# Two-layer modulated transformer: mixed attention branches, dense FFN, then mixture of experts

A Trainium2 kernel in raw Bass, and a series of changes to it. Each change is traced through the code, then its result is given.

Each engine runs its own instruction stream, and counted semaphores are the only order between engines. Weights arrive by DMA into rings; the scalar engine makes a rounded high part, the vector engine subtracts it for the low part, and the tensor engine multiplies with both. Eight PSUM banks are handed out in the sequence that `psum_order` lists, every eighth use falling to the same bank, with `bank_full` raised by the tensor engine and `bank_free` by whichever engine reads the result. In attention, each unit passes through scores, a maximum on the vector engine, `ACT.Exp` into a small ring `prob`, a division there by the vector engine, PE transposes copied to `pT`, and a value product for every four units. Most modulation columns are computed on the vector engine between other work, ahead of the norms that use them.

## The inputs

The reference program's inputs, by name, type and shape:

~~~text
x: float32 [1, 256, 1024]
c: float32 [1, 1024]
ctx: float32 [1, 256, 1024]
c_ctx: float32 [1024]
w_mod: float32 [2, 1024, 6144]
b_mod: float32 [2, 6144]
norm1_g: float32 [2, 1024]
norm2_g: float32 [2, 1024]
w_in: float32 [2, 1024, 5888]
w_br_fourier: float32 [2, 256, 1024]
conv_dw: float32 [2, 31, 256]
conv_b: float32 [2, 256]
conv_norm_g: float32 [2, 256]
w_br_conv: float32 [2, 256, 1024]
pool_w: float32 [2, 4, 64, 64]
pool_scale: float32 [2, 256]
w_br_pool: float32 [2, 256, 1024]
q_norm_g: float32 [2, 64]
k_norm_g: float32 [2, 64]
w_br_attn: float32 [2, 512, 1024]
w_out: float32 [2, 1024, 1024]
ffn_w1: float32 [1, 1024, 2816]
ffn_w3: float32 [1, 1024, 2816]
ffn_w2: float32 [1, 2816, 1024]
moe_router: float32 [1, 1024, 8]
moe_w1: float32 [1, 8, 1024, 3584]
moe_w3: float32 [1, 8, 1024, 3584]
moe_w2: float32 [1, 8, 3584, 1024]
~~~

## The kernel

This version passes the check below. Parts that the changes do not touch are left out, as marked.

~~~python
from contextlib import ExitStack
import numpy as np
import concourse.bass as bass
from concourse import mybir
F32 = mybir.dt.float32
F32R = mybir.dt.float32r
I32 = mybir.dt.int32
ALU = mybir.AluOpType
ACT = mybir.ActivationFunctionType
AX = mybir.AxisListType.X
P = 128
DEPTH, D, LAT, CTX = 2, 1024, 256, 256
T = LAT + CTX
KD = D // P
GRID_W = 64
EPS = 1e-6
HD = 64
NH, NKV = 8, 2
CONV_K = 31
HALO = CONV_K // 2
PADT = LAT + 2 * HALO
WINDOWS = (2, 4, 8, 16)
F_TILES = 2816 // P
E, FE_TILES = 8, 3584 // P
SLOTS = P
BRANCH_ORDER = (0, 2, 3, 1)
BRANCH_K = (2, 2, 2, 4)
BLOCK_KV, BLOCK_Q, BLOCK_FC, BLOCK_GP, BLOCK_BRANCH, BLOCK_OUT, N_BLOCKS = 0, 1, 3, 5, 7, 23, 27
BLOCK_LEN = [KD * 256] * BLOCK_BRANCH + [(KD + BRANCH_K[i]) * 256 for i in BRANCH_ORDER for _ in range(4)] \
    + [KD * 256] * 4
SLOT_LEN = max(BLOCK_LEN)
RING = 3
TILE_RING = 3
MOD_FIRST = 2 * KD
MOD_LATER = 6 * KD - MOD_FIRST
MOD_EXTRA = 4
MOD_RING = 2
MOE_UNROLL = 4
MOE_TURNS = FE_TILES // MOE_UNROLL
CHUNK = 3 * D
BEFORE = {"ffn_y_free": 1, "scatter_free": 1, "moe_up_full": 2, "moe_down_full": 4, "moe_split": 4, "sums_read": 1}
COLS = {}
# ... lines 43 to 47 left out
VEC_LEN = _at
CONST = {}
_at = 0
for _name, _n in (("ones", P), ("eps", 1), ("ident", P), ("heads", P), ("rot", P), ("dup0", P), ("dup1", P), ("chan_cos", P),
                  ("chan_sin", P), ("pair", 2), ("below", P), ("iota", P), ("iota8", 8), ("seq", 2 * 512),
                  ("cos", LAT), ("sin", LAT)):
    CONST[_name] = (_at, _at + _n)
    _at += _n
CONST_LEN = _at
POOL_LEN = 2 * 2 * 512
LOGITS, EQUAL, FIRST, REST, SECOND, MASK, COMB, RANK, TOP, GAP, ODDS, WEIGHT = range(12)
LAG = 3
def attention_units(layer):
    return [(s, g, qt, j) for s in range(2 - layer) for g in range(NKV) for qt in range(2) for j in range(4)]
def psum_order(layer):
    streams = range(2 - layer)
    order = ["norm1", "k", "v"] + [f"q{t}" for t in range(4)]
    order += ["F0", "F1", "ca0", "ca1"]
    order += [f"heads{t}" for t in range(5)]
    order += ["cg0", "cg1", "P0", "P1", "vtok"]
    order += [f"rot{t}" for t in range(5)]
    order += [f"Y{s}{c}" for s in streams for c in range(2)] + [f"Z{s}{c}" for s in streams for c in range(2)]
    order += [f"f{s}{c}" for s in streams for c in range(2)] + [f"p{s}{c}" for s in streams for c in range(2)]
    order += ["dup0", "dup1"]
    n = len(attention_units(layer))
    for u in range(n + LAG + 1):
        if u < n:
            order.append(f"S{u}")
        if LAG <= u < n + LAG:
            order.append(f"T{u - LAG}")
        if u > LAG and (u - LAG - 1) % 4 == 3:
            order.append(f"V{(u - LAG - 1) // 4}")
    for i in BRANCH_ORDER:
        if i == 1:
            order.append("convnorm")
        for j in range(KD):
            order += [f"gate{i}{j}", f"branch{i}{j}"]
    order += [f"out{j}" for j in range(KD - 1)]
    return order + [f"out{KD - 1}", "norm2"]
TILES = [("k", BLOCK_KV, 0), ("v", BLOCK_KV, 1)] + [(f"q{t}", BLOCK_Q + t // 2, t % 2) for t in range(4)] \
    + [(name, BLOCK_FC + t // 2, t % 2) for t, name in enumerate(("F0", "F1", "ca0", "ca1"))] \
    + [(name, BLOCK_GP + t // 2, t % 2) for t, name in enumerate(("cg0", "cg1", "P0", "P1"))] \
    + [(f"gate{i}{j}", BLOCK_BRANCH + 4 * b + j // 2, j % 2) for b, i in enumerate(BRANCH_ORDER) for j in range(KD)]
H_BEFORE = {(0, "norm1"): 0, (0, "norm2"): 2 * KD, (1, "norm1"): 4 * KD, (1, "norm2"): 6 * KD}
NORMS = list(H_BEFORE)
LAST_GATE = TILES[-1][0]
TILE_NO = {name: n for n, (name, _, _) in enumerate(TILES)}
def build(nc, xT_in, consts_in, pool_in, vec_in, cond_in, rows_in, router_in, first_in, mod_in, attn_in, ffn13_in, ffn2_in, moe_in, out):
    with ExitStack() as ctx:
        def sb(name, shape, dt=F32):
            return ctx.enter_context(nc.sbuf_tensor(name, shape, dt))
        sems = {}
        def S(name):
            if name not in sems:
                sems[name] = ctx.enter_context(nc.semaphore(name))
            return sems[name]
# ... lines 104 to 106 left out
        top = [0]
        def at(name, shape, off=None, dt=F32, parts=P):
            n = int(np.prod(shape))
            if off is None:
                off = top[0]
                top[0] += (n + 7) // 8 * 8
            assert off + n <= room - 32, (name, off + n, room)
            return nc.alloc_sbuf_tensor_at(name, [parts, *shape], dt, offset=base + 4 * off)
# ... lines 115 to 124 left out
        R = at("R", [16, 2, E])
# ... lines 126 to 129 left out
        W = at("W", [MOE_UNROLL * CHUNK])
# ... lines 131 to 159 left out
        prob_at = top[0]
        prob = at("prob", [3, T])
        sq = at("sq", [2, T], prob_at)
        vch = at("vch", [T], prob_at)
        poolm = (poolm0, at("pool_windows1", [2, T], prob_at + T))
        ypad = at("ypad", [2, 2, PADT])
        fT = at("fT", [2, T])
        plT = at("plT", [2, T])
        attnT_at = top[0]
        attnT = at("attnT", [4, T])
        Xf = at("Xf", [2, T], attnT_at)
        Xp = at("Xp", [2, T], attnT_at + 2 * T)
        ht = at("ht", [4, LAT], attnT_at)
        nsq = sg
        top[0] = shared
        shift0 = at("shift_tiles", [KD, D])
        crow = at("cond_rows", [D + 2 * P], parts=2)
        scale0 = at("scale_tiles", [KD, KD, P], region)
        top[0] = after_h
        f13s = [[at(f"f13_{part}{s}", [2, KD, P], dt=F32R) for part in ("high", "low")] for s in range(2)]
        f2h = at("f2_high", [2, D], dt=F32R)
        f2l = at("f2_low", [2, D], dt=F32R)
        fsil = at("fsil", [2, T])
        fprod = at("fprod", [2, T])
# ... lines 184 to 203 left out
        banks = [ctx.enter_context(nc.psum_tensor(f"bank{b}", [P, 512], F32)) for b in range(8)]
        def C(name):
            a, b = CONST[name]
            return const[:, a:b]
        def V(layer, name):
            a, b = COLS[name]
            return vec[:, layer, a:b]
# ... lines 211 to 216 left out
        def filled(eng, layer, name):
            b, k = use[layer, name]
            eng.wait_ge(S(f"bank_full{b}"), k + 1)
            return banks[b]
        def free(layer, name):
            return S(f"bank_free{use[layer, name][0]}")
        def read(eng, layer, name):
            eng.wait_ge(free(layer, name), use[layer, name][1] + 1)
        class Next:
            def __init__(self, eng):
                self.eng, self.seen = eng, {}
            def __call__(self, name, n=1):
                self.seen[name] = self.seen.get(name, 0) + n
                self.eng.wait_ge(S(name), self.seen[name])
        def block_at(layer, idx):
            n = layer * N_BLOCKS + idx
            return n % RING, n // RING
        def raw_tile(layer, idx, col):
            w = slots[block_at(layer, idx)[0]][:, 0:KD * 256].rearrange("p (k n) -> p k n", k=KD)
            return w[:, :, col * P:(col + 1) * P]
        blk = ctx.enter_context(nc.Block())
        @blk.sync
        def _(sp):
            sp.dma_start(crow[:, :], rows_in).then_inc(S("rows_in"), 16)
            sp.dma_start(cond[:, :], cond_in).then_inc(S("cond_in"), 16)
            sp.dma_start(vec[:, :, :], vec_in).then_inc(S("vec_in"), 16)
            early = CONST["eps"][1]
            for j in range(KD):
# ... lines 245 to 250 left out
            for layer in range(DEPTH):
                if layer:
                    sp.wait_ge(S("ffn_low_ready"), 3 * F_TILES // 2)
                for idx in range(N_BLOCKS):
# ... lines 255 to 262 left out
                    elif last >= 0:
                        tiles = [t for t, (_, b, _) in enumerate(TILES) if b == last]
                        sp.wait_ge(S("tile_low_ready"), layer * len(TILES) + tiles[-1] + 1)
                    sp.dma_start(slots[s][:, 0:n], attn_in[layer, idx, :, 0:n]).then_inc(S(f"block_in{s}"), 16)
                    if layer == 0 and idx == 1:
# ... lines 268 to 289 left out
            def chunks(n):
                with sp.Fori(0, E * MOE_TURNS) as it:
                    for u in range(MOE_UNROLL):
                        m = it * MOE_UNROLL + (n * E * FE_TILES + u + 1)
                        slot = (u + 1) % MOE_UNROLL
                        sp.wait_ge(S("moe_split"), m + 1)
                        sp.dma_start(chunk[slot], moe_in[it * MOE_UNROLL + (u + 1)]).then_inc(S(f"chunk_in{slot}"), 16)
# ... lines 297 to 307 left out
        def _(pool):
            pool.wait_ge(S("mod_shift_ready"), KD)
            for n in range(MOD_LATER + 6 * KD):
                r, turn = n % MOD_RING, n // MOD_RING
                if turn:
                    pool.wait_ge(S("mod_tile_used"), n - MOD_RING + 1)
                pool.dma_start(mring[:, r], mod_in[n]).then_inc(S(f"mod_in{r}"), 16)
        @blk.tensor
        def _(pe):
            nxt = Next(pe)
            mm = pe.matmul
            def opened(layer, name):
                b, k = use[layer, name]
                if k:
                    pe.wait_ge(S(f"bank_free{b}"), k)
                return banks[b]
            def done(layer, name, ins):
                ins.then_inc(S(f"bank_full{use[layer, name][0]}"), 1)
            def block_ready(layer, idx):
                s, k = block_at(layer, idx)
                pe.wait_ge(S(f"block_in{s}"), 16 * (k + 1))
                return slots[s][:, 0:KD * 256].rearrange("p (k n) -> p k n", k=KD)
            def sum_squares(layer, name, n):
                ni = NORMS.index((layer, name))
                b = opened(layer, name)
                pe.wait_ge(S("square_used"), (ni + 1) * (KD - 1))
                mm(b[:, 0:n], C("ones"), root[:, 0:n], start=True, stop=False)
                pe.wait_ge(S("square_ready"), (ni + 1) * KD)
                done(layer, name, mm(b[:, 0:n], C("ones"), nsq[:, 1, 0:n], start=False, stop=True))
# ... lines 337 to 354 left out
            def attention(layer):
                units = attention_units(layer)
                read(pe, layer, "vtok")
                read(pe, layer, "dup1")
                def scores(u):
                    s, g, qt, j = units[u]
                    h = 4 * g + j
                    half = slice(64 * (h % 2), 64 * (h % 2) + 64)
                    a, z = (0, T) if s == 0 else (LAT, T)
                    q0 = s * LAT + qt * P
                    b = opened(layer, f"S{u}")
                    done(layer, f"S{u}", mm(b[:, 0:z - a], qk[half, 1 + h // 2, q0:q0 + P], kdup[half, g, a:z],
                                            start=True, stop=True))
                def turned(u):
                    s = units[u][0]
                    nxt("prob_ready")
                    b = opened(layer, f"T{u}")
                    for c in range(4 - 2 * s):
                        last = pe.transpose(b[:, c * P:(c + 1) * P], prob[:, u % 3, c * P:(c + 1) * P], C("ident"))
                    done(layer, f"T{u}", last)
                def values(v):
                    s, g, qt, _ = units[4 * v]
                    for u in range(4 * v, 4 * v + 4):
                        read(pe, layer, f"T{u}")
                    b = opened(layer, f"V{v}")
                    n = 4 - 2 * s
                    for half in range(2):
                        for c in range(n):
                            last = mm(b[64 * half:64 * half + 64, 0:256], vtok[:, 2 * s + c, 64 * g:64 * g + 64],
                                      pT[:, v % 2, c, half::2, :], start=c == 0, stop=c == n - 1)
                    done(layer, f"V{v}", last)
                for u in range(len(units) + LAG + 1):
                    if u < len(units):
                        scores(u)
                    if LAG <= u < len(units) + LAG:
                        turned(u - LAG)
                    if u > LAG and (u - LAG - 1) % 4 == 3:
                        values((u - LAG - 1) // 4)
            def attention_half(layer):
                N = T if layer == 0 else LAT
                streams = range(2 - layer)
                last_stream = 1 - layer
                if layer:
                    sum_squares(layer, "norm1", T)
                def project(name, n=N):
                    t = layer * len(TILES) + TILE_NO[name]
                    r = t % TILE_RING
                    pe.wait_ge(S("tile_low_ready"), t + 1)
# ... lines 403 to 407 left out
                    done(layer, name, last)
                pair = [(TILE_NO[name] + layer * len(TILES), opened(layer, name)) for name in ("k", "v")]
                for t, _ in pair:
                    pe.wait_ge(S("tile_low_ready"), t + 1)
                for k in range(KD):
# ... lines 413 to 516 left out
                for b in range(8):
                    pe.wait_ge(S(f"bank_free{b}"), len(range(b, uses_to[layer], 8)))
            modulation()
            pe.wait_ge(S("vec_in"), 16)
# ... lines 521 to 586 left out
            def experts(n):
# ... lines 588 to 590 left out
                gather(0)
                def turn_weighted(half):
                    if half == 0:
                        pe.wait_ge(S("weighted_ready"), n + 1)
                    else:
                        pe.wait_ge(S("turned_read"), 4 * n + 2)
                    for r in range(2 * half, 2 * half + 2):
# ... lines 598 to 600 left out
                        last.then_inc(S("turned_full"), 1)
                def scatter(e, half):
                    if half == 0:
                        pe.wait_ge(S("sums_read"), e + (n * E + 2))
# ... lines 605 to 611 left out
                def expert(e, first=False):
                    m0 = e * FE_TILES + n * E * FE_TILES
                    def up(m, u):
# ... lines 615 to 620 left out
                        last.then_inc(S("moe_up_full"), 1)
                    def turned(m, u):
                        pe.wait_ge(S("moe_product"), m + 1)
                        pe.transpose(banks[2 + u % 2][:, 0:SLOTS], mprod[:, u % 2, :], C("ident")).then_inc(S("moe_turned"), 1)
                    def down(m, u, start=False, stop=False):
                        pe.wait_ge(S("moe_act_low"), m + 1)
# ... lines 627 to 678 left out
        def _(act):
# ... lines 680 to 684 left out
            def modulation():
                for s in range(2):
                    for hf in range(2):
                        act.wait_ge(S("cond_spread"), 2 * s + hf + 1)
                        fn(csb[s][:, hf * 512:(hf + 1) * 512], banks[2 * s + hf][:, :], ACT.Silu).then_inc(S("cs_row_ready"), 1)
                act.wait_ge(S("const_early_in"), 16)
                act.wait_ge(S("x_in"), 16)
                squares(0, "norm1", T)
            def slice_high(s, turn):
                act.wait_ge(S(f"ffn13_in{s}"), turn * 16 + 16)
                fn(f13s[s][0][:], f13[s], ACT.Copy).then_inc(S("ffn_high_ready"), 1)
# ... lines 696 to 711 left out
            def norm(layer, name, n):
                if layer or name == "norm2":
                    squares(layer, name, n)
                b = filled(act, layer, name)
                fn(root[:, 0:n], b[:, 0:n], ACT.Sqrt, bias=C("eps"), scale=1.0 / D).then_inc(free(layer, name), 1)
                shift = 0 if name == "norm1" else 3 * KD
                for k in range(KD):
                    for s in range(n // LAT):
                        nxt("h_scaled")
                        bias = modT[:, layer, shift + k, s:s + 1]
                        if layer and name == "norm2":
                            fn(hT[:, k, :], hT[:, k, :], ACT.Identity, bias=bias).then_inc(S("h_ready"), 1)
                        else:
                            fn(hh[:, k, s * LAT:(s + 1) * LAT], ht[:, (2 * k + s) % 4, :], ACT.Identity, bias=bias) \
                                .then_inc(S("h_high_ready"), 1)
            def split(layer, n):
# ... lines 728 to 732 left out
                if n >= TILE_RING:
                    filled(act, layer, TILES[n - TILE_RING][0])
                fn(wh[:, (layer * len(TILES) + n) % TILE_RING], raw_tile(layer, idx, col), ACT.Copy).then_inc(S("tile_high_ready"), 1)
            def attention_half(layer):
                N = T if layer == 0 else LAT
# ... lines 738 to 748 left out
                for t in range(5):
                    n = T if t == 0 else N
                    b = filled(act, layer, f"heads{t}")
                    fn(hsq[:, t, 0:n], b[:, 0:n], ACT.Sqrt, bias=C("eps"), scale=1.0 / HD) \
                        .then_inc(free(layer, f"heads{t}"), 1)
                for c in range(2):
# ... lines 755 to 757 left out
                for c in range(2):
                    split(layer, TILE_NO[f"P{c}"] + TILE_RING)
                units = attention_units(layer)
                def keep_turned(u):
                    s, g, qt, j = units[u]
                    n = 4 - 2 * s
                    v = u // 4
                    if j == 0 and v >= 2:
                        filled(act, layer, f"V{v - 2}")
                    b = filled(act, layer, f"T{u}")
                    fn(pT[:, v % 2, 0:n, j, :], b[:, 0:n * P].rearrange("p (c q) -> p c q", q=P), ACT.Copy) \
                        .then_inc(free(layer, f"T{u}"), 1)
                for u in range(len(units) + LAG):
                    if u >= LAG:
                        keep_turned(u - LAG)
                    if u < len(units):
                        n = T if units[u][0] == 0 else CTX
                        nxt("negmax_ready")
                        b = filled(act, layer, f"S{u}")
                        fn(prob[:, u % 3, 0:n], b[:, 0:n], ACT.Exp, bias=stat[:, u % 4, 0:1], scale=HD ** -0.5,
                           accum_out=stat[:, u % 4, 1:2]).then_inc(free(layer, f"S{u}"), 1)
                step = 0
                for i in BRANCH_ORDER:
                    if i == 1:
                        act.wait_ge(S("conv_summed"), layer + 1)
                        for c in range(2):
                            fn(csq[:, c, 0:N], conv[:, c, 0:N], ACT.Square).then_inc(S("conv_square_ready"), 1)
                        b = filled(act, layer, "convnorm")
                        fn(root[:, 0:N], b[:, 0:N], ACT.Sqrt, bias=C("eps"), scale=1.0 / 256) \
                            .then_inc(free(layer, "convnorm"), 1)
                        for c in range(2):
# ... lines 789 to 803 left out
            def turn(i, last):
                act.wait_ge(S("ffn2_in"), i * 16 + 16)
                act.wait_ge(S("ffn_y_free"), i * KD + 1)
                fn(f2h[:, :, :], f2, ACT.Copy).then_inc(S("ffn_high_ready"), 1)
                for s in range(2):
                    act.wait_ge(S("ffn_up1_full"), i * 2 + (s + 1))
                    fn(fsil[:, s, :], banks[2 * s][:, :], ACT.Silu).then_inc(S("ffn_silu_ready"), 1)
                    act.wait_ge(S("ffn_product_ready"), i * 2 + (s + 1))
                    fn(fah[:, s, :], fprod[:, s, :], ACT.Copy).then_inc(S("ffn_act_high_ready"), 1)
                    if not last:
                        act.wait_ge(S("ffn_up3_full"), i * 2 + (s + 1))
                        slice_high(s, i + 1)
# ... lines 816 to 824 left out
            act.wait_ge(S("gap_ready"), 1)
            fn(R[:, ODDS, 0, 0:2], R[:, GAP, 0, 0:2], ACT.Exp).then_inc(S("odds_ready"), 1)
            def chunk_high(m, u, turn):
                act.wait_ge(S(f"chunk_in{u}"), turn * 16 + 16)
                act.wait_ge(S("moe_up_full"), m + 1)
                fn(m13h[:, u % 2], chunk[u][:, 0:2 * D].rearrange("p (k n) -> p k n", k=KD), ACT.Copy).then_inc(S("moe_up_high"), 1)
                act.wait_ge(S("moe_down_full"), m + 1)
                fn(m2h[:, u, :], chunk[u][:, 2 * D:CHUNK], ACT.Copy).then_inc(S("moe_down_high"), 1)
            def gathered_high(count):
                for hf in range(2):
                    act.wait_ge(S("gather_full"), count + (hf + 1))
                    fn(hgh[:, 4 * hf:4 * hf + 4, :], banks[6 + hf][:, :].rearrange("p (k s) -> p k s", k=4), ACT.Copy) \
                        .then_inc(S("gathered_high"), 1)
            def experts(n):
                def keep_weighted(half):
                    for r in range(2 * half, 2 * half + 2):
                        act.wait_ge(S("turned_full"), n * 4 + r + 1)
                        fn(PwT[:, r * 512:(r + 1) * 512], banks[6 + r % 2][:, :], ACT.Copy).then_inc(S("turned_read"), 1)
# ... lines 843 to 845 left out
                def sums(e):
                    act.wait_ge(S("moe_down_full"), e * FE_TILES + (n * E * FE_TILES + FE_TILES + 4))
                    fn(ysum[:, 0:512], banks[4][:, :], ACT.Copy)
                    fn(ysum[:, 512:D], banks[5][:, :], ACT.Copy).then_inc(S("sums_read"), 1)
# ... lines 850 to 852 left out
                    def silu(m, u):
                        act.wait_ge(S("moe_up_full"), m + 3)
                        fn(msil[:, u % 2, :], banks[u % 2][:, 0:P], ACT.Silu).then_inc(S("moe_silu"), 1)
                    def act_high(m, u):
                        act.wait_ge(S("moe_turned"), m + 1)
                        fn(mah[:, u % 2, :], banks[2 + u % 2][:, 0:SLOTS], ACT.Copy).then_inc(S("moe_act_high"), 1)
# ... lines 859 to 886 left out
        def _(dve):
# ... lines 888 to 890 left out
            def step(ins, lag=0):
                own[0] += 1
                ins.then_inc(S("dve_own"), 1)
                if own[0] > lag:
                    dve.wait_ge(S("dve_own"), own[0] - lag)
# ... lines 896 to 906 left out
            def spread(tile, s, start, out_):
                return dve.tensor_tensor_reduce(out=junk[:, :] if s else tile, in0=tile, in1=csb[s], scale=1.0,
                                                scalar=start, op0=ALU.mult, op1=ALU.add, accum_out=out_)
            def mod_tile(n):
# ... lines 911 to 913 left out
                if layer == 0:
                    if n:
                        dve.wait_ge(S("mod_tile_used"), n)
                    spread(mring[:, r], 1, vec[:, 0, col:col + 1], modT[:, 0, col, 1:2])
                spread(mring[:, r], 0, vec[:, layer, col:col + 1], modT[:, layer, col, 0:1]).then_inc(S("mod_tile_used"), 1)
            def modulation():
                dve.wait_ge(S("vec_in"), 16)
                dve.wait_ge(S("cs_row_ready"), 4)
                for j in range(KD):
# ... lines 923 to 926 left out
                    if j:
                        dve.wait_ge(S("mod_shift_ready"), j)
                    spread(shift0[:, j], 1, vec[:, 0, j:j + 1], modT[:, 0, j, 1:2])
                    spread(shift0[:, j], 0, vec[:, 0, j:j + 1], modT[:, 0, j, 0:1]).then_inc(S("mod_shift_ready"), 1)
                bias = vec[:, 0, KD:2 * KD].unsqueeze(2).broadcast_to([P, KD, 2])
                dve.wait_ge(S("mod_scale_full"), 1)
                tt(modT[:, 0, KD:2 * KD, :], banks[4][:, 0:2 * KD].rearrange("p (q v) -> p q v", v=2), bias, ALU.add) \
                    .then_inc(S("mod_scale_read"), 1)
                dve.wait_ge(S("mod_scale_read"), 1)
                dve.wait_ge(S("mod_shift_ready"), KD)
            def gains(layer, name):
                n = int(name == "norm2")
                ns = 2 - (layer and n)
                gain = V(layer, name).unsqueeze(2).broadcast_to([P, KD, ns])
                a = (1 + 3 * n) * KD
                step(stt(out=scale[:, n, :, 0:ns], in0=modT[:, layer, a:a + KD, 0:ns], scalar=1.0, in1=gain,
                         op0=ALU.add, op1=ALU.mult))
            def slice_low(s, turn):
                dve.wait_ge(S("ffn_high_ready"), 3 * turn + (s + 1))
                tt(f13s[s][1][:], f13[s], f13s[s][0][:].bitcast(F32), ALU.subtract).then_inc(S("ffn_low_ready"), 1)
            def norm(layer, name, n):
                read(dve, layer, name)
                step(dve.reciprocal(rstd[:, 0:n], root[:, 0:n]))
                whole = layer == 1 and name == "norm2"
                shift = 0 if name == "norm1" else 3 * KD
                units = [(s, k) for k in range(KD) for s in range(n // LAT)]
                def low(s, k):
                    nxt("h_high_ready")
                    a = slice(s * LAT, (s + 1) * LAT)
                    stt(out=hl[:, k, a], in0=ht[:, (2 * k + s) % 4, :], scalar=modT[:, layer, shift + k, s:s + 1],
                        in1=hh[:, k, a].bitcast(F32), op0=ALU.add, op1=ALU.subtract).then_inc(S("h_ready"), 1)
                for m, (s, k) in enumerate(units):
                    if m >= 2 and not whole:
                        low(*units[m - 2])
                        if m >= 4:
                            dve.wait_ge(S("h_ready"), nxt.seen["h_high_ready"] - 2)
                    stt(out=hT[:, k, :] if whole else ht[:, (2 * k + s) % 4, :], in0=xT[:, k, s * LAT:(s + 1) * LAT],
                        scalar=scale[:, int(name == "norm2"), k, s:s + 1], in1=rstd[:, s * LAT:(s + 1) * LAT],
                        op0=ALU.mult, op1=ALU.mult).then_inc(S("h_scaled"), 1)
                if not whole:
                    for s, k in units[-2:]:
                        low(s, k)
            def split(layer, n):
                if n >= len(TILES):
                    return
                _, idx, col = TILES[n]
                nxt("tile_high_ready")
                r = (layer * len(TILES) + n) % TILE_RING
                tt(wl[:, r], raw_tile(layer, idx, col), wh[:, r].bitcast(F32), ALU.subtract).then_inc(S("tile_low_ready"), 1)
            def attention_half(layer):
                N = T if layer == 0 else LAT
# ... lines 978 to 997 left out
                for t in range(5):
# ... lines 999 to 1001 left out
                    stt(out=qk[:, t, 0:n], in0=qk[:, t, 0:n], scalar=V(layer, "k_g" if t == 0 else "q_g"),
                        in1=hsq[:, t, 0:n], op0=ALU.mult, op1=ALU.mult).then_inc(S("head_normed"), 1)
                for c in range(2):
                    read(dve, layer, f"ca{c}")
                    read(dve, layer, f"cg{c}")
                    y = ypad[:, c, 0:ns, HALO:HALO + LAT]
                    tt(y, y, sg[:, c, 0:N].rearrange("p (s t) -> p s t", t=LAT), ALU.mult).then_inc(S("conv_gated"), 1)
                    split(layer, TILE_NO[f"cg{c}"] + TILE_RING)
                for c in range(2):
# ... lines 1011 to 1019 left out
                for t in range(5):
                    b = filled(dve, layer, f"rot{t}")
                    tt(hsq[:, t, LAT:T], b[:, 0:LAT], C("sin"), ALU.mult).then_inc(free(layer, f"rot{t}"), 1)
                for t in range(5):
                    read(dve, layer, f"rot{t}")
                tt(qk[:, :, 0:LAT], hsq[:, :, 0:LAT], hsq[:, :, LAT:T], ALU.add).then_inc(S("roped"), 1)
                dve.wait_ge(S("roped"), layer + 1)
                for s in range(ns):
# ... lines 1028 to 1035 left out
                for s in range(ns):
                    for c in range(2):
                        b = filled(dve, layer, f"f{s}{c}")
                        dve.tensor_copy(fT[:, c, s * LAT:(s + 1) * LAT], b[:, 0:LAT]).then_inc(free(layer, f"f{s}{c}"), 1)
                for s in range(ns):
                    for c in range(2):
                        b = filled(dve, layer, f"p{s}{c}")
                        w = V(layer, "pool_scale")[:, c:c + 1]
                        for h in range(2):
                            part = slice(64 * h, 64 * h + 64)
                            last = ts(plT[part, c, s * LAT:(s + 1) * LAT], b[part, h * LAT:(h + 1) * LAT], w[part], None, ALU.mult)
                        last.then_inc(free(layer, f"p{s}{c}"), 1)
                for g in range(NKV):
                    b = filled(dve, layer, f"dup{g}")
                    dve.tensor_copy(kdup[:, g, :], b[:, :]).then_inc(free(layer, f"dup{g}"), 1)
                def maximum(u):
                    n = T if units[u][0] == 0 else CTX
                    b = filled(dve, layer, f"S{u}")
                    step(dve.tensor_reduce(stat[:, u % 4, 3:4], b[:, 0:n], AX, ALU.max))
                    ts(stat[:, u % 4, 0:1], stat[:, u % 4, 3:4], -HD ** -0.5, None, ALU.mult).then_inc(S("negmax_ready"), 1)
                def normalise(u):
                    n = T if units[u][0] == 0 else CTX
                    read(dve, layer, f"S{u}")
                    step(dve.reciprocal(stat[:, u % 4, 2:3], stat[:, u % 4, 1:2]))
                    ts(prob[:, u % 3, 0:n], prob[:, u % 3, 0:n], stat[:, u % 4, 2:3], None, ALU.mult) \
                        .then_inc(S("prob_ready"), 1)
                def keep_values(v):
                    s, g, qt, _ = units[4 * v]
                    b = filled(dve, layer, f"V{v}")
                    q0 = s * LAT + qt * P
                    dve.tensor_copy(attnT[:, 2 * g:2 * g + 2, q0:q0 + P], b[:, 0:256].rearrange("p (c q) -> p c q", q=P)) \
                        .then_inc(free(layer, f"V{v}"), 1)
                for u in range(len(units) + LAG + 2):
                    if u < len(units):
                        maximum(u)
                    if 1 <= u <= len(units):
                        normalise(u - 1)
                    if u > LAG + 1 and (u - LAG - 2) % 4 == 3:
                        keep_values((u - LAG - 2) // 4)
                dve.wait_ge(S("conv_gated"), 2 * layer + 2)
                def tap(k, c):
                    src = ypad[:, c, 0:ns, k:k + LAT]
                    dst = conv[:, c, 0:N].rearrange("p (s t) -> p s t", t=LAT)
                    w = V(layer, "taps")[:, c * CONV_K + k:c * CONV_K + k + 1]
                    if k == 0:
                        step(ts(dst, src, w, V(layer, "conv_b")[:, c:c + 1], ALU.mult, ALU.add), lag=1)
                    else:
                        step(stt(out=dst, in0=src, scalar=w, in1=dst, op0=ALU.mult, op1=ALU.add), lag=1)
                taps = [(k, c) for k in range(CONV_K) for c in range(2)]
                for bi, i in enumerate(BRANCH_ORDER):
                    if i == 1:
                        read(dve, layer, "convnorm")
                        if layer == 0:
                            dve.wait_ge(S("mod_tile_used"), 3 * KD)
                        step(dve.reciprocal(rstd[:, 0:N], root[:, 0:N]))
                        for c in range(2):
                            stt(out=conv[:, c, 0:N], in0=conv[:, c, 0:N], scalar=V(layer, "conv_g")[:, c:c + 1],
                                in1=rstd[:, 0:N], op0=ALU.mult, op1=ALU.mult).then_inc(S("conv_normed"), 1)
                    for j in range(KD):
                        n = KD * bi + j
                        read(dve, layer, f"gate{i}{j}")
                        b = filled(dve, layer, f"branch{i}{j}")
                        if bi == 0:
                            tt(merged[:, j, 0:N], sg[:, n % 2, 0:N], b[:, 0:N], ALU.mult).then_inc(free(layer, f"branch{i}{j}"), 1)
                        else:
                            tt(sq[:, n % 2, 0:N], sg[:, n % 2, 0:N], b[:, 0:N], ALU.mult).then_inc(free(layer, f"branch{i}{j}"), 1)
                            read(dve, layer, f"branch{i}{j}")
                            add = tt(merged[:, j, 0:N], merged[:, j, 0:N], sq[:, n % 2, 0:N], ALU.add)
                            if bi == 3:
                                add.then_inc(S("merged_ready"), 1)
                            else:
                                step(add)
                        split(layer, TILE_NO[f"gate{i}{j}"] + TILE_RING)
                        if taps:
# ... lines 1110 to 1118 left out
                if layer == 0:
                    dve.wait_ge(S("mod_tile_used"), MOD_LATER)
                    gains(0, "norm2")
                for j in range(KD):
# ... lines 1123 to 1127 left out
                    b = filled(dve, layer, f"out{j}")
                    for s in range(ns):
                        x = xT[:, j, s * LAT:(s + 1) * LAT]
                        last = stt(out=x, in0=b[:, s * LAT:(s + 1) * LAT], scalar=modT[:, layer, 2 * KD + j, s:s + 1], in1=x,
                                   op0=ALU.mult, op1=ALU.add)
                    last.then_inc(free(layer, f"out{j}"), 1)
                norm(layer, "norm2", N)
# ... lines 1135 to 1138 left out
            def mod_pair(i, pair):
                for q in range(2):
                    dve.wait_ge(S(f"mod_in{q}"), (2 * i + pair) * 16 + 16 * ((MOD_LATER + MOD_EXTRA) // MOD_RING + 1))
                    if pair == 0:
                        dve.wait_ge(S("mod_tile_used"), i * 4 + (MOD_LATER + MOD_EXTRA + q))
                        spread(mring[:, q], 1, 0.0, msum[:, 0, q, 1:2])
                    spread(mring[:, q], 0, 0.0, msum[:, pair, q, 0:1]).then_inc(S("mod_tile_used"), 1)
                dve.wait_ge(S("mod_tile_used"), (2 * i + pair) * 2 + (MOD_LATER + MOD_EXTRA + 2))
                a = 2 * i + (22 * pair)
                ns = 2 - pair
                bias = vec[:, 1, bass.ds(a, 2)].unsqueeze(2).broadcast_to([P, 2, ns])
                tt(modT[:, 1, bass.ds(a, 2), 0:ns], msum[:, pair, :, 0:ns], bias, ALU.add).then_inc(S("mod_pair_kept"), 1)
            def turn(i, last):
                dve.wait_ge(S("ffn_high_ready"), 3 * i + 3)
                tt(f2l[:, :, :], f2, f2h[:, :, :].bitcast(F32), ALU.subtract).then_inc(S("ffn_low_ready"), 1)
                for s in range(2):
                    mod_pair(i, s)
                    dve.wait_ge(S("ffn_silu_ready"), i * 2 + (s + 1))
                    dve.wait_ge(S("ffn_up3_full"), i * 2 + (s + 1))
                    tt(fprod[:, s, :], fsil[:, s, :], banks[2 * s + 1][:, :], ALU.mult).then_inc(S("ffn_product_ready"), 1)
                    dve.wait_ge(S("ffn_act_high_ready"), i * 2 + (s + 1))
                    tt(fal[:, s, :], fprod[:, s, :], fah[:, s, :].bitcast(F32), ALU.subtract).then_inc(S("ffn_act_ready"), 1)
                    if not last:
                        slice_low(s, i + 1)
                dve.wait_ge(S("ffn_y_free"), i * KD + 1)
                for d in range(KD):
                    if last:
                        add_square(1, "norm1", d - 1, T)
                    dve.wait_ge(S("ffn_y_full"), i * KD + (d + 1))
                    for s in range(2):
                        x = xT[:, d, s * LAT:(s + 1) * LAT]
                        last_ins = stt(out=x, in0=banks[4 + d % 4][:, s * LAT:(s + 1) * LAT],
                                       scalar=modT[:, 0, 5 * KD + d, s:s + 1], in1=x, op0=ALU.mult, op1=ALU.add)
                    last_ins.then_inc(S("ffn_y_free"), 1)
# ... lines 1173 to 1176 left out
            dve.wait_ge(S("ffn_y_free"), 1 + KD * F_TILES // 2)
            dve.wait_ge(S("mod_pair_kept"), F_TILES)
            dve.wait_ge(S("mod_tile_used"), MOD_LATER + 6 * KD)
            gains(1, "norm1")
            gains(1, "norm2")
# ... lines 1182 to 1187 left out
            def choose(src, one, at):
                for t in range(2):
                    step(dve.tensor_reduce(top[:, at + t:at + t + 1], R[:, src, t], AX, ALU.max))
                    step(stt(out=R[:, EQUAL, t], in0=R[:, src, t], scalar=top[:, at + t:at + t + 1], in1=iota8,
                             op0=ALU.is_equal, op1=ALU.mult))
                    step(dve.tensor_reduce(top[:, 6 + t:7 + t], R[:, EQUAL, t], AX, ALU.max))
                    step(ts(R[:, one, t], R[:, EQUAL, t], top[:, 6 + t:7 + t], None, ALU.is_equal))
            choose(LOGITS, FIRST, 0)
            step(stt(out=R[:, REST], in0=R[:, FIRST], scalar=-3.0e38, in1=R[:, LOGITS], op0=ALU.mult, op1=ALU.add))
            choose(REST, SECOND, 2)
            tt(R[:, MASK], R[:, FIRST], R[:, SECOND], ALU.add).then_inc(S("mask_ready"), 1)
            dve.wait_ge(S("mask_ready"), 1)
            tt(R[:, GAP, 0, 0:2], top[:, 2:4], top[:, 0:2], ALU.subtract).then_inc(S("gap_ready"), 1)
            dve.wait_ge(S("rank_full"), 1)
            step(ts(R[:, EQUAL], R[:, MASK], -1.0, 1000.0, ALU.add, ALU.mult))
# ... lines 1203 to 1216 left out
            def chunk_low(m, u):
                dve.wait_ge(S("moe_up_high"), m + 1)
                tt(m13l[:, u % 2], chunk[u][:, 0:2 * D].rearrange("p (k n) -> p k n", k=KD), m13h[:, u % 2].bitcast(F32),
                   ALU.subtract).then_inc(S("moe_up_low"), 1)
                dve.wait_ge(S("moe_down_high"), m + 1)
                tt(m2l[:, u, :], chunk[u][:, 2 * D:CHUNK], m2h[:, u, :].bitcast(F32), ALU.subtract).then_inc(S("moe_split"), 1)
            def gathered_low(count):
                for hf in range(2):
                    dve.wait_ge(S("gathered_high"), count + (hf + 1))
                    tt(hgl[:, 4 * hf:4 * hf + 4, :], banks[6 + hf][:, :].rearrange("p (k s) -> p k s", k=4),
                       hgh[:, 4 * hf:4 * hf + 4, :].bitcast(F32), ALU.subtract).then_inc(S("gathered_low"), 1)
            step(dve.memset(Pm[:, :, E * SLOTS:(E + 1) * SLOTS], 0.0))
            def experts(n):
                if n:
                    step(ts(R[:, RANK], R[:, RANK], -float(SLOTS), None, ALU.add))
                def select(t, a, z):
                    n_e = z - a
                    iota = C("iota").unsqueeze(1).broadcast_to([P, n_e, SLOTS])
                    rank = R[:, RANK, t, a:z].unsqueeze(2).broadcast_to([P, n_e, SLOTS])
                    return tt(Pm[:, t, a * SLOTS:z * SLOTS].rearrange("p (e s) -> p e s", s=SLOTS), iota, rank, ALU.is_equal)
# ... lines 1237 to 1242 left out
                def select_rest():
                    for t in range(2):
                        step(select(t, 1, E))
                        comb = R[:, COMB, t].unsqueeze(2).broadcast_to([P, E, SLOTS])
                        last = tt(Pw[:, t], Pm[:, t, 0:E * SLOTS].rearrange("p (e s) -> p e s", s=SLOTS), comb, ALU.mult)
                    last.then_inc(S("weighted_ready"), 1)
                def update(e, half):
                    if half == 0:
                        dve.wait_ge(S("scatter_free"), e * 4 + (n * 4 * E + 1))
# ... lines 1252 to 1259 left out
                def expert(e, first=False):
                    m0 = e * FE_TILES + n * E * FE_TILES
                    def product(m, u):
                        dve.wait_ge(S("moe_silu"), m + 1)
                        tt(mprod[:, u % 2, :], msil[:, u % 2, :], banks[u % 2][:, P:2 * P], ALU.mult).then_inc(S("moe_product"), 1)
                    def act_low(m, u):
                        dve.wait_ge(S("moe_act_high"), m + 1)
                        tt(mal[:, u % 2, :], banks[2 + u % 2][:, 0:SLOTS], mah[:, u % 2, :].bitcast(F32), ALU.subtract) \
                            .then_inc(S("moe_act_low"), 1)
# ... lines 1269 to 1295 left out
def constants():
    c = np.zeros((P, CONST_LEN), np.float64)
    def put(name, a):
        c[:a.shape[0], CONST[name][0]:CONST[name][1]] = a
# ... lines 1300 to 1316 left out
    put("pair", np.tile(np.eye(2), (2, 1)))
    put("below", (i[:, None] < i[None, :]).astype(float))
    put("iota", np.tile(i[None, :], (P, 1)))
    put("iota8", np.tile(E - np.arange(E)[None, :], (P, 1)))
# ... lines 1321 to 1341 left out
def tiled(w, width):
    k, n = w.shape
    return w.reshape(k // P, P, n // width, width).transpose(2, 1, 0, 3).reshape(n // width, P, k // P * width)
def columns(v):
    return np.ascontiguousarray(v.reshape(-1, P).T)
def layout(a):
# ... lines 1348 to 1351 left out
    for l in range(DEPTH):
        def put(name, v):
            vec[:, l, COLS[name][0]:COLS[name][1]] = v
# ... lines 1355 to 1360 left out
        put("q_g", np.tile(a["q_norm_g"][l], 2)[:, None])
        put("k_g", np.tile(a["k_norm_g"][l], 2)[:, None])
# ... lines 1363 to 1415 left out
def kernel(**inputs):
# ... lines 1417 to 1420 left out
    args = [nc.dram_tensor(f"in_{name}", v.shape, mybir.dt.from_np(v.dtype), kind="ExternalInput").ap() for name, v in arrays.items()]
    out = nc.dram_tensor("outT", (P, KD, LAT), F32, kind="ExternalOutput").ap()
# ... lines 1423 to 1426 left out
~~~

## The check

Each version is built for the chip and then run in the instruction-level simulator with its race detector on. The run must end, and the outputs must be finite and agree with the reference within bounds. A version can fail by a data race (a PSUM bank conflict among them), a semaphore race, a deadlock, NaN or inf, wrong values, a read of memory that it has not written, or a refusal by the build. The simulator fills memory that was never written with NaN and refuses most reads of bytes that still belong to an earlier tile.

## Change 1, to the kernel above

~~~diff
--- before.py
+++ after.py
@@ -767,9 +767,9 @@
                     b = filled(act, layer, f"T{u}")
                     fn(pT[:, v % 2, 0:n, j, :], b[:, 0:n * P].rearrange("p (c q) -> p c q", q=P), ACT.Copy) \
                         .then_inc(free(layer, f"T{u}"), 1)
-                for u in range(len(units) + LAG):
-                    if u >= LAG:
-                        keep_turned(u - LAG)
+                for u in range(len(units) + 4):
+                    if u % 2 and u >= 4:
+                        keep_turned(u - 4)
                     if u < len(units):
                         n = T if units[u][0] == 0 else CTX
                         nxt("negmax_ready")
~~~

The scalar engine's attention loop now runs to `len(units) + 4` and calls `keep_turned(u - 4)` on odd `u` only, in place of `keep_turned(u - LAG)` on every `u`. Two things are to be checked: whether every `T{u}` is copied to `pT` and its `bank_free` count raised, and whether `prob[:, u % 3]` has been transposed for unit `u - 3` before `ACT.Exp` rewrites it.

`keep_turned(u)` waits for `T{u}`, copies it to `pT` and raises `free(layer, f"T{u}")`. Layer 0 has 32 units, so the loop runs `u` from 0 to 35 and the guard admits 5, 7, ..., 35. Those trips serve units 1, 3, ..., 31. No even unit is copied or freed, and `T4`, eight uses after `T0` and so in the same bank, would wait for that free in the tensor engine's trip 7.

`ACT.Exp` of unit 3 writes `prob[:, 0]`, because 3 % 3 is 0. The transposes of unit 0 read the same buffer. Ahead of the write the scalar engine waits for the fourth `negmax_ready` and for `S3`; its first `keep_turned` comes only at `u` = 5.

The tensor engine issues `scores(3)` before `turned(0)`, so a full `S3` says nothing of `T0`. On the vector engine `maximum(3)` follows `normalise(0)` and `normalise(1)`, and none of them waits for `T0`. The write of unit 3 is therefore unordered against unit 0's transposes. This happens at unit 3, before the missing free can stop the tensor engine.

Verdict: it fails with a data race.

Result: the version failed with a data race.

~~~text
RaceCondition: Single-core race (core 0)
WRITE(prob_83) without proper synchronization with prior op READ(prob_83) which is PE instruction #467, but this WRITE is only synchronized with PE instructions through #466.
Prior Instruction I-1148 :  PE Matmult wait:S[bank_free0]>=6 out=[dt.float32@bank0_set:[[512, 128], [1, 128]]] in=[dt.float32@const_50_set+129:[[2827, 128], [1, 128]], dt.float32@prob_83_set:[[1536, 128], [1, 128]]] start_tensor_calc=True stop_tensor_calc=True is_transpose=True tile_size=(128, 128) tile_position=(0, 0) 
[cut]
~~~

## Change 2, to the kernel above

~~~diff
--- before.py
+++ after.py
@@ -378,18 +378,21 @@
                         read(pe, layer, f"T{u}")
                     b = opened(layer, f"V{v}")
                     n = 4 - 2 * s
-                    for half in range(2):
-                        for c in range(n):
+                    for c in range(n):
+                        for half in range(2):
                             last = mm(b[64 * half:64 * half + 64, 0:256], vtok[:, 2 * s + c, 64 * g:64 * g + 64],
                                       pT[:, v % 2, c, half::2, :], start=c == 0, stop=c == n - 1)
                     done(layer, f"V{v}", last)
-                for u in range(len(units) + LAG + 1):
-                    if u < len(units):
-                        scores(u)
-                    if LAG <= u < len(units) + LAG:
-                        turned(u - LAG)
-                    if u > LAG and (u - LAG - 1) % 4 == 3:
-                        values((u - LAG - 1) // 4)
+                n = len(units)
+                for p in range(n // 2 + 2):
+                    if 2 * p < n:
+                        scores(2 * p)
+                        scores(2 * p + 1)
+                    for u in (2 * p - 3, 2 * p - 2):
+                        if 0 <= u < n:
+                            turned(u)
+                    if p >= 3 and p % 2:
+                        values((p - 3) // 2)
             def attention_half(layer):
                 N = T if layer == 0 else LAT
                 streams = range(2 - layer)
~~~

The tensor engine now issues attention in pairs of `scores`, then up to two `turned` and a `values`, and `values` alternates `half` inside `c`. Two things are to be checked: whether the two halves' interleaved accumulation groups in one bank keep their partial sums, and whether the new issue order agrees with the bank uses that `psum_order` assigns and the order in which the other engines free them.

`values` writes 64 output partitions per half: half 0 on 0–63, half 1 on 64–127, each with its own `start=c == 0`. The Trainium skill's PSUM page says that a starting matmul clears written-bits only in the 32-partition quadrants it writes, and that groups in different quadrants of a bank are independent. Half 1's start leaves half 0's sum intact. `last` is still half 1 with `c` = `n - 1`.

`psum_order` lists `S4 T1 S5 T2 S6 T3 S7 T4 V0`; the engine issues `S4 S5 T1 T2 S6 S7 T3 T4 V0`. Only neighbours trade places, and a bank recurs every eighth use, so each bank keeps its sequence and counts.

From `S8` on, `S{u}` reuses the bank of `T{u-7}`, issued at least one whole trip earlier; `S9` needs `T2`, for example. `T{2p-2}` needs `normalise(2p-2)`, which follows `maximum(2p-1)`, and `S{2p-1}` belongs to the previous trip. `values(v)` needs copies through `T{4v+3}`, issued just before it. Layer 0's 18 trips issue 32 scores, 32 transposes and 8 values, so no wait depends on later work.

Verdict: it passes the check.

Result: the version passed the check.

## Change 3, on top of change 2

~~~diff
--- before.py
+++ after.py
@@ -70,13 +70,11 @@
     order += [f"f{s}{c}" for s in streams for c in range(2)] + [f"p{s}{c}" for s in streams for c in range(2)]
     order += ["dup0", "dup1"]
     n = len(attention_units(layer))
-    for u in range(n + LAG + 1):
-        if u < n:
-            order.append(f"S{u}")
-        if LAG <= u < n + LAG:
-            order.append(f"T{u - LAG}")
-        if u > LAG and (u - LAG - 1) % 4 == 3:
-            order.append(f"V{(u - LAG - 1) // 4}")
+    for p in range(n // 2 + 2):
+        order += [f"S{u}" for u in (2 * p, 2 * p + 1) if u < n]
+        order += [f"T{u}" for u in (2 * p - 3, 2 * p - 2) if 0 <= u < n]
+        if p >= 3 and p % 2:
+            order.append(f"V{(p - 3) // 2}")
     for i in BRANCH_ORDER:
         if i == 1:
             order.append("convnorm")
@@ -171,6 +169,7 @@
         Xp = at("Xp", [2, T], attnT_at + 2 * T)
         ht = at("ht", [4, LAT], attnT_at)
         nsq = sg
+        probs = [prob[:, 0], prob[:, 1], prob[:, 2], root]
         top[0] = shared
         shift0 = at("shift_tiles", [KD, D])
         crow = at("cond_rows", [D + 2 * P], parts=2)
@@ -370,7 +369,7 @@
                     nxt("prob_ready")
                     b = opened(layer, f"T{u}")
                     for c in range(4 - 2 * s):
-                        last = pe.transpose(b[:, c * P:(c + 1) * P], prob[:, u % 3, c * P:(c + 1) * P], C("ident"))
+                        last = pe.transpose(b[:, c * P:(c + 1) * P], probs[u % 4][:, c * P:(c + 1) * P], C("ident"))
                     done(layer, f"T{u}", last)
                 def values(v):
                     s, g, qt, _ = units[4 * v]
@@ -770,15 +769,17 @@
                     b = filled(act, layer, f"T{u}")
                     fn(pT[:, v % 2, 0:n, j, :], b[:, 0:n * P].rearrange("p (c q) -> p c q", q=P), ACT.Copy) \
                         .then_inc(free(layer, f"T{u}"), 1)
-                for u in range(len(units) + LAG):
-                    if u >= LAG:
-                        keep_turned(u - LAG)
+                for u in range(len(units) + 4):
+                    if u % 2 and u >= 4:
+                        keep_turned(u - 4)
                     if u < len(units):
                         n = T if units[u][0] == 0 else CTX
                         nxt("negmax_ready")
                         b = filled(act, layer, f"S{u}")
-                        fn(prob[:, u % 3, 0:n], b[:, 0:n], ACT.Exp, bias=stat[:, u % 4, 0:1], scale=HD ** -0.5,
+                        fn(probs[u % 4][:, 0:n], b[:, 0:n], ACT.Exp, bias=stat[:, u % 4, 0:1], scale=HD ** -0.5,
                            accum_out=stat[:, u % 4, 1:2]).then_inc(free(layer, f"S{u}"), 1)
+                    if u % 2 and 3 <= u < len(units) + 3:
+                        keep_turned(u - 3)
                 step = 0
                 for i in BRANCH_ORDER:
                     if i == 1:
@@ -1060,7 +1061,7 @@
                     n = T if units[u][0] == 0 else CTX
                     read(dve, layer, f"S{u}")
                     step(dve.reciprocal(stat[:, u % 4, 2:3], stat[:, u % 4, 1:2]))
-                    ts(prob[:, u % 3, 0:n], prob[:, u % 3, 0:n], stat[:, u % 4, 2:3], None, ALU.mult) \
+                    ts(probs[u % 4][:, 0:n], probs[u % 4][:, 0:n], stat[:, u % 4, 2:3], None, ALU.mult) \
                         .then_inc(S("prob_ready"), 1)
                 def keep_values(v):
                     s, g, qt, _ = units[4 * v]
@@ -1068,13 +1069,13 @@
                     q0 = s * LAT + qt * P
                     dve.tensor_copy(attnT[:, 2 * g:2 * g + 2, q0:q0 + P], b[:, 0:256].rearrange("p (c q) -> p c q", q=P)) \
                         .then_inc(free(layer, f"V{v}"), 1)
-                for u in range(len(units) + LAG + 2):
+                for u in range(len(units) + 5):
                     if u < len(units):
                         maximum(u)
                     if 1 <= u <= len(units):
                         normalise(u - 1)
-                    if u > LAG + 1 and (u - LAG - 2) % 4 == 3:
-                        keep_values((u - LAG - 2) // 4)
+                    if u >= 8 and u % 4 == 0:
+                        keep_values((u - 8) // 4)
                 dve.wait_ge(S("conv_gated"), 2 * layer + 2)
                 def tap(k, c):
                     src = ypad[:, c, 0:ns, k:k + LAT]
~~~

`psum_order` takes the paired order, `root` becomes a fourth probability buffer through `probs`, and the scalar and vector loops are rewritten without `LAG`. Two things are to be checked: whether `root` holds no value still needed while attention uses it, and whether `keep_turned` reaches every unit once and orders the transposes of unit `u - 4` before `ACT.Exp` rewrites `probs[u % 4]`.

The scalar engine's `norm` leaves a square root in `root`, and the vector engine consumes it in `step(dve.reciprocal(rstd[:, 0:n], root[:, 0:n]))`, which waits for its own completion. Attention first writes `root` for unit 3, behind the fourth `negmax_ready`, raised later in the vector engine's program. The next owner is the `convnorm` Sqrt, after `keep_turned(31)` in layer 0 (15 in layer 1) has waited for the last transposes. No live value is overwritten.

In layer 0 the scalar loop runs `u` from 0 to 35. After `Exp`, odd `u` from 3 to 33 copies units 0, 2, ..., 30; before `Exp`, odd `u` from 5 to 35 copies 1, 3, ..., 31. Each unit comes once, in rising order. `Exp` of unit 4 follows `keep_turned(0)` from trip 3, `Exp` of unit 5 follows `keep_turned(1)` in its own trip, and later pairs repeat this.

`keep_turned(2p-3)` needs probabilities that depend on `maximum(2p-2)`, not on the `Exp` of unit 2p+1 behind it. `psum_order` now equals the tensor engine's issue order, and `keep_values` at 8, 12, ..., 36 frees `V0` to `V7`.

Verdict: it passes the check.

Result: the version passed the check.

## Change 4, on top of change 3

~~~diff
--- before.py
+++ after.py
@@ -56,7 +56,6 @@
 CONST_LEN = _at
 POOL_LEN = 2 * 2 * 512
 LOGITS, EQUAL, FIRST, REST, SECOND, MASK, COMB, RANK, TOP, GAP, ODDS, WEIGHT = range(12)
-LAG = 3
 def attention_units(layer):
     return [(s, g, qt, j) for s in range(2 - layer) for g in range(NKV) for qt in range(2) for j in range(4)]
 def psum_order(layer):
@@ -369,7 +368,7 @@
                     nxt("prob_ready")
                     b = opened(layer, f"T{u}")
                     for c in range(4 - 2 * s):
-                        last = pe.transpose(b[:, c * P:(c + 1) * P], probs[u % 4][:, c * P:(c + 1) * P], C("ident"))
+                        last = pe.transpose(b[:, c * P:(c + 1) * P], prob[:, u % 3, c * P:(c + 1) * P], C("ident"))
                     done(layer, f"T{u}", last)
                 def values(v):
                     s, g, qt, _ = units[4 * v]
~~~

The definition of `LAG` is removed, and the transposes in `turned` read `prob[:, u % 3]` in place of `probs[u % 4]`. Two things are to be checked: whether no use of `LAG` remains in the file, and whether the buffer that `turned` reads for each unit is the one that `ACT.Exp` and `normalise` wrote for that unit.

In the version it starts from, `psum_order` and `attention` count in `p`, the scalar loop runs to `len(units) + 4` and the vector loop to `len(units) + 5`. None of these printed lines names `LAG`, so removing the constant changes none of them.

`ACT.Exp` and `normalise` place unit `u` in `probs[u % 4]`: units 0 to 2 in `prob[:, 0]` to `prob[:, 2]`, unit 3 in `root`, unit 4 in `prob[:, 0]`. `turned` now reads `prob[:, u % 3]`. Units 0 to 2 agree. For unit 3 it reads `prob[:, 0]`, while that unit's values lie in `root`.

Before those transposes the tensor engine waits for the fourth `prob_ready`, from `normalise(3)`, and for the free of `S3`, eight uses earlier in the same bank, raised by `Exp` of unit 3. The scalar engine then copies `T0` and runs `Exp` of unit 4, which writes `prob[:, 0]` without waiting for `T3`. `normalise(3)` follows `maximum(4)` but not that `Exp`. The read and the write are unordered, and in either order the transposed values are not unit 3's.

Verdict: it fails with a data race.

Result: the version failed with a data race.

~~~text
RaceCondition: Single-core race (core 0)
READ(prob_83) without proper synchronization with prior op WRITE(prob_83) which is Activation instruction #71, but this READ is only synchronized with Activation instructions through #69.
Prior Instruction I-6159 : ACT Activation wait:S[bank_full1]>=7 out=[dt.float32@prob_83_set:[[1536, 128], [1, 512]], dt.float32@stat_58_set+1:[[16, 128], [1, 1]]] in=[dt.float32@bank1_set:[[512, 128], [1, 512]], dt.float32@stat_58_set:[[16, 128], [1, 1]], 0.125, 0] func=ActivationFunctionType.Exp  update:S[bank_free1]++1
[cut]
~~~

## Change 5, to the kernel above

~~~diff
--- before.py
+++ after.py
@@ -936,11 +936,9 @@
                 dve.wait_ge(S("mod_shift_ready"), KD)
             def gains(layer, name):
                 n = int(name == "norm2")
-                ns = 2 - (layer and n)
-                gain = V(layer, name).unsqueeze(2).broadcast_to([P, KD, ns])
+                gain = V(layer, name).unsqueeze(2).broadcast_to([P, KD, 2])
                 a = (1 + 3 * n) * KD
-                step(stt(out=scale[:, n, :, 0:ns], in0=modT[:, layer, a:a + KD, 0:ns], scalar=1.0, in1=gain,
-                         op0=ALU.add, op1=ALU.mult))
+                step(stt(out=scale[:, n], in0=modT[:, layer, a:a + KD, :], scalar=1.0, in1=gain, op0=ALU.add, op1=ALU.mult))
             def slice_low(s, turn):
                 dve.wait_ge(S("ffn_high_ready"), 3 * turn + (s + 1))
                 tt(f13s[s][1][:], f13[s], f13s[s][0][:].bitcast(F32), ALU.subtract).then_inc(S("ffn_low_ready"), 1)
~~~

`gains` now computes both condition columns of `scale[:, n]` for every layer and norm, while `mod_pair` keeps its `ns`. Two things are to be checked: whether `norm` takes from `scale` only columns that hold the intended gains, and whether every element of `modT[:, layer, a:a + KD, :]` has been written before `gains` reads it, `gains(1, "norm2")` included.

`norm` takes `scale[:, int(name == "norm2"), k, s:s + 1]` with `s` in `range(n // LAT)`. In layer 1 it is called as `norm(layer, "norm2", N)` with `N` = `LAT`, so only `s` = 0 is taken. For both layer 0 gains and for `gains(1, "norm1")` the old `ns` was already 2. The columns that `norm` uses keep their values.

`gains(1, "norm2")` has `a` = 4 * 8 = 32 and now reads `modT[:, 1, 32:40, :]`, 16 values per partition. `mod_pair` runs in 11 turns with `a = 2 * i + (22 * pair)`: pair 0 writes columns 0–21 with `ns` = 2, pair 1 writes 22–43 with `ns` = 1. Columns 32–39 come from pair 1 in turns 5 to 8, through `0:ns`, so only condition 0 is stored. The `mod_tile` write of condition 1 stands under `if layer == 0`.

Eight of the 16 values are unwritten when `stt` reads them. `gains(1, "norm1")` just before it reads columns 8–15, which have both conditions. A chip would carry the stray words only into a `scale` column that `norm` leaves alone; the broken rule is the simulator's.

Verdict: it reads memory that it has not written, or goes out of bounds.

Result: the version read memory that it had not written, or went out of bounds.

~~~text
RuntimeError: Attempt to read data for sbuf tensor modT_55 (id: 13) accessed memory that's partially uninitialized
~~~

## Change 6, to the kernel above

~~~diff
--- before.py
+++ after.py
@@ -70,13 +70,11 @@
     order += [f"f{s}{c}" for s in streams for c in range(2)] + [f"p{s}{c}" for s in streams for c in range(2)]
     order += ["dup0", "dup1"]
     n = len(attention_units(layer))
-    for u in range(n + LAG + 1):
-        if u < n:
-            order.append(f"S{u}")
-        if LAG <= u < n + LAG:
-            order.append(f"T{u - LAG}")
-        if u > LAG and (u - LAG - 1) % 4 == 3:
-            order.append(f"V{(u - LAG - 1) // 4}")
+    for p in range(n // 2 + 2):
+        order += [f"S{u}" for u in (2 * p, 2 * p + 1) if u < n]
+        order += [f"T{u}" for u in (2 * p - 3, 2 * p - 2) if 0 <= u < n]
+        if p >= 3 and p % 2:
+            order.append(f"V{(p - 3) // 2}")
     for i in BRANCH_ORDER:
         if i == 1:
             order.append("convnorm")
~~~

`psum_order` lists the attention uses in the paired order, while the loops of the tensor, scalar and vector engines stay as they were. Two things are to be checked: whether the uses that fall to one bank are issued by `attention` in the sequence `psum_order` gives them, and whether no `bank_free` wait in `opened` depends on work that the tensor engine issues only later.

`psum_order` now lists `S4 S5 T1 T2 S6 S7 T3 T4 V0 S8 S9 T5 T6`, while `attention` issues `S4 T1 S5 T2 S6 T3 S7 T4 V0 S8 T5 S9 T6`. Only neighbours such as `S5` and `T1` trade places. One bank's uses lie eight places apart, and none moves by more than one, so every bank sees its uses in the listed sequence. Both orders hold 32 scores, 32 transposes and 8 values in layer 0, so later uses keep their banks.

For the waits, count eight places back. From `S8` on, an even `S{u}` needs `Exp` of unit `u - 3`; that follows `keep_turned(u - 6)`, and `T{u-6}` was issued in trip `u - 3`. An odd `S{u}` needs the copy of `T{u-8}`.

`T6` needs `Exp` of unit 6, and `T5` needs the copy of `T2`, which the scalar engine makes before `Exp` of unit 5; `prob_ready` demands both anyway. `T8` needs `keep_values(0)`, which the vector engine runs before `normalise(8)`. `V1` needs `Exp` of unit 8, ahead of the `T7` copy that `values(1)` reads. Every wait rests on work already issued.

Verdict: it passes the check.

Result: the version passed the check.
